# A change to a kernel

A Trainium2 kernel in raw Bass. Each change is traced through the code before it is run; then its result is given, and at the end why.

## The inputs

From the reference program:

~~~python
D_MODEL = 1024
BATCH = 1
SEQ = 512
DEPTH = 2
CHUNK = 64
D_MIX = D_MODEL
HEAD_DIM = 64
N_Q_HEADS = 8
N_KV_HEADS = 2
GQA_GROUP = N_Q_HEADS // N_KV_HEADS
D_ATTN = N_Q_HEADS * HEAD_DIM
D_KV = N_KV_HEADS * HEAD_DIM
WINDOW = 128
WINDOW_CHUNKS = WINDOW // CHUNK
ROPE_THETA = 10000.0
D_LRU = D_MIX - D_ATTN
LRU_BLOCKS = 8
LRU_BLOCK_DIM = D_LRU // LRU_BLOCKS
LRU_CONV_WIDTH = 4
LRU_C = 8.0
D_IN_PROJ = D_ATTN + 2 * D_KV + 2 * D_LRU
D_FF = 3 * D_MODEL
FFN_CONV_WIDTH = 3
N_MOD = 6
NORM_EPS = 1e-6
MASK_VALUE = -1e30
kernel_name = "hybrid_swa_sink_rglru_convffn_sandwich_adaln"
~~~

The reference program's inputs, by name, type and shape:

~~~text
x: float32 [1, 512, 1024]
c: float32 [1, 1024]
positions: int32 [1, 512]
ada_w: float32 [2, 1024, 6144]
ada_b: float32 [2, 6144]
mix_pre_g: float32 [2, 1024]
mix_post_g: float32 [2, 1024]
w_in: float32 [2, 1024, 1792]
attn_sinks: float32 [2, 8]
lru_conv_w: float32 [2, 4, 512]
lru_conv_b: float32 [2, 512]
lru_w_a: float32 [2, 8, 64, 64]
lru_b_a: float32 [2, 512]
lru_w_x: float32 [2, 8, 64, 64]
lru_b_x: float32 [2, 512]
lru_lambda: float32 [2, 512]
grp_g_attn: float32 [2, 512]
grp_g_lru: float32 [2, 512]
w_out: float32 [2, 1024, 1024]
ffn_pre_g: float32 [2, 1024]
ffn_post_g: float32 [2, 1024]
ffn_w_up: float32 [2, 1024, 6144]
ffn_conv_w: float32 [2, 3, 6144]
ffn_conv_b: float32 [2, 6144]
ffn_w_down: float32 [2, 3072, 1024]
~~~

## The kernel

This version passes the check below. Parts that the changes do not touch are left out, as marked.

~~~python
import numpy as np
import concourse.bass as bass
from concourse import mybir
from contextlib import ExitStack
P = 128
DEPTH, SEQ, D = 2, 512, 1024
CHUNK, HD, NQ, NKV = 64, 64, 8, 2
D_ATTN, D_LRU = 512, 512
DFF = 3072
EPS = 1e-6
MASK = -1e30
THETA = 10000.0
KT = D // P
AT, LT = D_ATTN // P, D_LRU // P
QT = SEQ // P
PAIRS = DFF // P
GROUPS = PAIRS // KT
PROJ = ["k"] + ["q"] * AT + ["v"] + ["x"] * LT + ["g"] * LT
NPROJ = len(PROJ)
NOUT = KT
GSTEP = 3 * KT
NCH = NPROJ + NOUT + GROUPS * GSTEP
NMOD = 6
CONVW = 4
FCONV = 3
HEADS = [j + half * AT for j in range(AT) for half in range(2)]
COLS = {}
# ... lines 28 to 52 left out
        self.sem, self.n, self.marks = sem, 0, 0
# ... lines 54 to 57 left out
GRP = 6
SLOTS_W = 6
PE_SHIFT = (1, 3, 5, 7)
SLAB = GRP * P
HALF = SEQ // 2
BACK = 2
def build(nc, A):
# ... lines 65 to 67 left out
    with ctx:
# ... lines 69 to 78 left out
        def sem(name):
            return ctx.enter_context(nc.semaphore(name))
# ... lines 81 to 84 left out
        I = sb("I", [P, 4, SEQ])
# ... lines 86 to 88 left out
        xc = at("xc", [P, 4, SEQ], stage_at + (KT + 4) * SEQ * 4)
# ... lines 90 to 102 left out
        gw = sb("gw", [P, 2 * LT, P])
        ones = sb("ones", [P, P])
        ident = sb("ident", [P, P])
        R = sb("R", [P, 4, SEQ])
# ... lines 107 to 122 left out
        ps = ctx.enter_context(nc.psum_tensor("ps", [P, 8 * SEQ], fp32))
        def bank(b, n=1):
            return ps[:, b * SEQ:(b + n) * SEQ]
        def xt(j):
            return x[:, j * SEQ:(j + 1) * SEQ]
        def yt(j):
            return y[:, j * SEQ:(j + 1) * SEQ]
# ... lines 130 to 150 left out
        RING = [n for n in range(DEPTH * NCH) if n not in SIDE]
        def ring_next(n, ahead):
            at_ = RING.index(n) + ahead
# ... lines 154 to 174 left out
        def block_pair(n, kt):
            if n < GRP:
                at_ = slice(kt * SLAB + n * P, kt * SLAB + (n + 1) * P)
# ... lines 178 to 202 left out
        bias2 = tiny[:, 72:88].rearrange("p (l c) -> p l c", l=DEPTH)
        sqo = [sb("sqo0", [P, SEQ])[:, :], sb("sqo1", [P, SEQ])[:, :], sq[:, :], ssq]
        nil = sb("nil", [P, P], fp32r)
        last_sq = sqo[0:2]
# ... lines 207 to 211 left out
        chunk_done, half_done = sem("chunk_done"), sem("half_done")
# ... lines 213 to 225 left out
        ssq_ready, cols_ready, sd_ready = sem("ssq_ready"), sem("cols_ready"), sem("sd_ready")
        rs_ready, rb_ready = sem("rs_ready"), sem("rb_ready")
        post_summed, post_cols, post_sd = sem("post_summed"), sem("post_cols"), sem("post_sd")
        post_rs, post_rb = sem("post_rs"), sem("post_rb")
        fac_ready, last_ready, y_scaled = sem("fac_ready"), sem("last_ready"), sem("y_scaled")
        x_half, xsq_ready, x_summed = sem("x_half"), sem("xsq_ready"), sem("x_summed")
        x_cols, x_sd, x_rs, x_rb = sem("x_cols"), sem("x_sd"), sem("x_rs"), sem("x_rb")
        sq_ready, sq_used = sem("sq_ready"), sem("sq_used")
# ... lines 234 to 239 stand in the diff
        swap_ready, v_pad = sem("swap_ready"), sem("v_pad")
        gate_mm, gates_done, aT_ready, b2_ready = sem("gate_mm"), sem("gates_done"), sem("aT_ready"), sem("b2_ready")
        root_ready, gated_ready, drive_ready = sem("root_ready"), sem("gated_ready"), sem("drive_ready")
        vw_mm, vw_ready = sem("vw_mm"), sem("vw_ready")
        s_mm, s_sub, s_exp, p_ready = sem("s_mm"), sem("s_sub"), sem("s_exp"), sem("p_ready")
        pt_mm, pt_copied, o_mm, o_squared = sem("pt_mm"), sem("pt_copied"), sem("o_mm"), sem("o_squared")
        gelu_ready, l_ready, lsq_ready = sem("gelu_ready"), sem("l_ready"), sem("lsq_ready")
        out_copied = sem("out_copied")
        p_base, p_taps, p_gelu, p_mul = sem("p_base"), sem("p_taps"), sem("p_gelu"), sem("p_mul")
        pair_hi, dn_half = sem("pair_hi"), sem("dn_half")
# ... lines 250 to 257 left out
        def pair_done(l, stage, h, i):
            if h == 0:
                return half_done, halves_before(l, stage) + i + 1
            first = [0, NPROJ, FFN0, NCH - GRP][stage]
            return chunk_done, l * NCH + first + 2 * i + 2
        def pair_bank(h, i):
            return bank([[0, 1, 2, 6], [3, 4, 5, 7]][h][i])
        def part_of(h):
            return slice(h * HALF, (h + 1) * HALF)
        STAT_BANK = [0, 4]
        POST_BANK = [1, 7]
        X_BANK = [6, 7]
        def norm_half(l, k, h):
            return 2 * (2 * l + k) + h + 1
        def folded(l, k, h):
            return h == 0 or (k == 1 and l == DEPTH - 1)
# ... lines 274 to 283 left out
        def two_heads(two, w):
            first = two * 2 * SEQ + w * P
            return y[:, first:first + P]
        def turned(j, n, h):
            first = j // 2 * 2 * SEQ + h * SEQ + j % 2 * CHUNK
# ... lines 289 to 298 left out
        GATE_BANKS = (2, 3)
# ... lines 300 to 307 left out
        FIRST_X = PROJ.index("x")
# ... lines 309 to 341 left out
        def _(sp):
# ... lines 343 to 354 left out
            sp.dma_start(gw[:, :, :], A["gw"][0]).then_inc(gw_in, 16)
# ... lines 356 to 387 left out
            for l in range(DEPTH):
                for i in range(NCH):
# ... lines 390 to 393 left out
                    if i in (NPROJ - 1, NCH - KT - 1):
                        first = l * NCH + (NPROJ + NOUT if i == NPROJ - 1 else NCH) - 2
# ... lines 396 to 408 left out
        def _(pool):
# ... lines 410 to 425 left out
            def link(ins):
                W.mark(ins)
                pool.wait_ge(pool_self, W.n)
# ... lines 429 to 465 left out
        def _(act):
# ... lines 467 to 476 left out
            def sd_step(m, src, dim, groups=1):
                act.wait_ge(cols_ready, m + 1)
                nc.scalar.activation(sd8[:, 0:groups * QT], src[:, 0:groups * QT], ACT.Sqrt, bias=eps,
                                     scale=1.0 / dim).then_inc(sd_ready, 1)
# ... lines 481 to 484 left out
            def post_root(l, k, h):
                at_ = slice(2 * h, 2 * h + 2)
# ... lines 487 to 492 left out
            def x_squares(l, k, h, q):
                act.wait_ge(x_half, 2 * (norm_half(l, k, h) - 1) + q + 1)
                nc.scalar.activation(xsq[q].rearrange("p (j t) -> p j t", j=4), x4[:, 4 * q:4 * q + 4, part_of(h)],
                                     ACT.Square).then_inc(xsq_ready, 1)
            def x_root(l, k, h):
                act.wait_ge(x_cols, norm_half(l, k, h))
                nc.scalar.activation(sdx[:, 2 * h:2 * h + 2], bank(STAT_BANK[h])[:, 2:4], ACT.Sqrt, bias=eps,
                                     scale=1.0 / D).then_inc(x_sd, 1)
            def hi_half(l, k, h, j):
                bias = mod[:, l * NMOD + 3, :] if k == 0 else mod[:, (l + 1) * NMOD, :]
                act.wait_ge(tmp_ready, h_ready(l, k, h, j))
                if j >= 4 and h == 0:
                    act.wait_ge(chunk_done, l * NCH + (NPROJ + NOUT if k == 0 else NCH))
                nc.scalar.activation(hH[:, j, part_of(h)], yt(j)[:, part_of(h)], ACT.Identity,
                                     bias=bias[:, j:j + 1], scale=1.0).then_inc(hi_ready, 1)
            act.wait_ge(consts, 2)
            nc.scalar.activation(nil[:, :], ones[:, :], ACT.Copy, scale=0.0).then_inc(nil_ready, 1)
            act.wait_ge(early_in, 48)
            nc.scalar.activation(ctmp, craw, ACT.Exp, scale=-1.0).then_inc(c_exp, 1)
            part = KT * SEQ // 4
            for h in range(4):
                act.wait_ge(x_in[h], 16)
                nc.scalar.activation(presq[h], x[:, h * part:(h + 1) * part], ACT.Square).then_inc(presq_ready, 1)
# ... lines 516 to 521 left out
            nc.scalar.activation(sp2[:, :, :], sp1[:, :, :], ACT.Exp, scale=-1.0).then_inc(sp_exp, 1)
            fetch_sqrt()
            sd_step(0, bank(7), D)
            def rope_tables():
# ... lines 526 to 531 left out
                nc.scalar.activation(cosT[:, :], cosT[:, :], ACT.Identity, bias=ones[:, 0:1],
                                     scale=-2.0).then_inc(rope_ready, 1)
            for kt in range(KT):
# ... lines 535 to 540 left out
                nc.scalar.activation(hH[:, kt, :], rt(kt), ACT.Identity, bias=mod[:, 0, kt:kt + 1],
                                     scale=1.0).then_inc(hi_ready, 1)
            split_step(GRP)
            def in_swaps(l, h, i):
                if i < 2:
                    cols = slice(0, 2 * HALF)
                else:
                    cols = slice(0, HALF)
                act.wait_ge(*pair_done(l, IN_, h, i))
                if rope_no(l, h, i) > 2:
                    act.wait_ge(rope_done, rope_no(l, h, i) - 2)
                if i == 2:
                    if h == 0:
                        act.wait_ge(v_pad, l + 1)
                    nc.scalar.activation(vT[:, CHUNK + h * HALF:CHUNK + (h + 1) * HALF],
                                         pair_bank(h, i)[:, HALF:2 * HALF], ACT.Copy).then_inc(v_copied, 1)
                for q4 in range(4):
                    o = q4 ^ 1
                    last = nc.scalar.activation(swaps[rope_no(l, h, i) % 2][32 * q4:32 * q4 + 32, cols],
                                                pair_bank(h, i)[32 * o:32 * o + 32, cols], ACT.Copy)
                last.then_inc(swap_ready, 1)
            for l in range(DEPTH):
                B = l * NCH
                par_l = par[:, l, :]
                def x_bias(j):
                    act.wait_ge(chunk_done, B + FIRST_X + j + 1)
                    nc.scalar.activation(xc[:, j, :], bank(in_bank(FIRST_X + j)), ACT.Identity, bias=pcol(l, "lcb", j),
                                         scale=pcol(l, "lcw", (CONVW - 1) * LT + j)).then_inc(x_base, 1)
                def gate_out(j):
                    act.wait_ge(chunk_done, B + FIRST_G + j + 1)
                    act.wait_ge(gated_ready, l * LT + j + 1)
                    if j < LT - 1:
                        nc.scalar.activation(xc[:, j, :], bank(in_bank(FIRST_G + j)), ACT.Copy).then_inc(g_copied, 1)
                    else:
                        nc.scalar.activation(xc[:, j, :], bank(in_bank(FIRST_G + j)),
                                             ACT.Gelu_apprx_tanh).then_inc(g_copied, 1)
                        fetch_sqrt()
                def gelus():
                    xcf = xc[:, 0:LT - 1, :].rearrange("p a b -> p (a b)")
# ... lines 580 to 584 left out
                                         ACT.Copy).then_inc(vw_ready, 1)
                def gate_tanhs(j):
                    act.wait_ge(sp_ready, 1)
                    act.wait_ge(ada_used, UNIT0 + 4)
# ... lines 589 to 594 stand in the diff
                                                    bias=bias2[rows, l, LT + j:LT + j + 1], scale=0.5)
                    last.then_inc(gates_done, 1)
                def decays(j):
                    self_wait()
                    rate, half_log = nspl[:, l, j:j + 1], spl[:, l, j:j + 1]
                    S.mark(nc.scalar.activation(Adec[:, j, :], R[:, j, :], ACT.Exp, bias=rate, scale=rate))
                    self_wait()
                    nc.scalar.activation(R[:, j, :], R[:, j, :], ACT.Tanh, bias=half_log,
                                         scale=half_log).then_inc(aT_ready, 1)
                def root():
                    act.wait_ge(b2_ready, (l + 1) * LT)
                    nc.scalar.activation(Rf, Rf, ACT.Sqrt, scale=0.25).then_inc(root_ready, 1)
                def exps(t):
                    act.wait_ge(s_sub, l * QT + t + 1)
                    if t >= 2:
                        act.wait_ge(pt_mm, l * QT + t - 1)
                    nc.scalar.activation(es[t % 2], es[t % 2], ACT.Exp)
                    for s in range(NQ):
                        cols = slice(s * P, (s + 1) * P)
                        last = nc.scalar.activation(scores[t % 2][:, cols], bank(0, 2)[:, cols], ACT.Exp,
                                                    bias=mx[t % 2][:, s:s + 1], scale=HD ** -0.5,
                                                    accum_out=den[t % 2][:, s:s + 1])
                    last.then_inc(s_exp, 1)
                def copy_pt(t):
                    act.wait_ge(pt_mm, l * QT + t + 1)
                    if t >= 2:
                        act.wait_ge(o_mm, l * QT + t - 1)
                    nc.scalar.activation(probsT[t % 2], bank(4, 2), ACT.Copy).then_inc(pt_copied, 1)
                def square_out(t):
                    act.wait_ge(o_mm, l * QT + t + 1)
                    nc.scalar.activation(sqo[t], bank(O_BANK), ACT.Square).then_inc(o_squared, 1)
# ... lines 626 to 630 left out
                def lru_square(j):
                    act.wait_ge(l_ready, l * LT + j + 1)
                    nc.scalar.activation(I[:, j, :], yt(AT + j), ACT.Square).then_inc(lsq_ready, 1)
                def lru_high(j):
                    act.wait_ge(lru_tmp, lru_no(l, j))
                    nc.scalar.activation(mH[:, AT + j, :], yt(AT + j), ACT.Copy).then_inc(lru_hi, 1)
                def out_evict(h, i):
# ... lines 638 to 644 left out
                    else:
                        nc.scalar.activation(last_sq[h], pair_bank(h, i), ACT.Square).then_inc(last_ready, 1)
# ... lines 647 to 849 left out
                if l + 1 < DEPTH:
                    act.dma_start(gw[:, :, :], A["gw"][l + 1]).then_inc(gw_in, 16)
# ... lines 852 to 857 left out
                for g in range(GROUPS):
                    for c in range(GRP if g == 0 else 0, 2 * KT):
# ... lines 860 to 867 left out
                        act.wait_ge(chunk_done, n + 1)
                        col = g * KT + p + (c % 2) * PAIRS
                        nc.scalar.activation(
                            R[:, c % 4, :], bank(up_bank(u)), ACT.Identity,
                            bias=par_l[:, COLS["fcb"] + col:COLS["fcb"] + col + 1],
                            scale=pcol(l, "fcw", 2 * 2 * PAIRS + col)).then_inc(f_base, 1)
                        if c % 2:
                            act.wait_ge(f_mul, f_no(l, u) // 2)
                            nc.scalar.activation(mH[:, p, :], I[:, 2 + p % 2, :], ACT.Copy).then_inc(act_hi, 1)
# ... lines 877 to 882 left out
                D0 = B + down_no(GROUPS - 1, 0)
                N0 = B + NCH
                def scale(j, part):
                    if l == DEPTH - 1:
                        nc.scalar.activation(scaled[j // 4][:, j % 4, part], yt(j)[:, part], ACT.Copy,
                                             scale=fac[:, l, 3, j:j + 1]).then_inc(y_scaled, 1)
# ... lines 889 to 897 left out
                scale(0, slice(0, SEQ))
                scale(1, slice(0, SEQ))
                def down_squares(h, i):
                    act.wait_ge(dn_half, l * 6 + 3 * h + i + 1)
                    src = y4[:, 2 + 2 * i:4 + 2 * i, part_of(h)]
                    two = lambda t: t.rearrange("p (j t) -> p j t", j=2)
                    if i == 0:
                        nc.scalar.activation(two(sum_of[h]), src, ACT.Square)
                    elif i == 1:
                        s = 1 + h
                        act.wait_ge(sq_used, add_no(l, 1, s) - 2)
                        nc.scalar.activation(two(sqb[add_no(l, 1, s) % 2]), src, ACT.Square).then_inc(sq_ready, 1)
                    else:
                        nc.scalar.activation(two(last_sq[h]), src, ACT.Square).then_inc(last_ready, 1)
                    scale(2 + 2 * i, part_of(h))
                    scale(3 + 2 * i, part_of(h))
                split_step(N0)
                down_squares(0, 0)
                split_step(N0 + 1)
                down_squares(0, 1)
# ... lines 918 to 925 stand in the diff
                split_step(N0 + 2)
                x_squares(l, 1, 0, 0)
                split_step(N0 + 3)
# ... lines 929 to 931 left out
                hi_half(l, 1, 0, 0)
                hi_half(l, 1, 0, 1)
                down_squares(1, 2)
                hi_half(l, 1, 0, 2)
                hi_half(l, 1, 0, 3)
                hi_half(l, 1, 0, 4)
                post_root(l, 1, 1)
                hi_half(l, 1, 0, 5)
                split_step(N0 + 4)
                hi_half(l, 1, 0, 6)
                hi_half(l, 1, 0, 7)
# ... lines 943 to 957 stand in the diff
            V = Tally(dve_self)
            TT, TS, STT = nc.vector.tensor_tensor, nc.vector.tensor_scalar, nc.vector.scalar_tensor_tensor
            def self_wait():
                dve.wait_ge(dve_self, V.n)
            def link(ins):
                V.mark(ins)
                self_wait()
            def lo_chunk(n):
                if n is None or n >= DEPTH * NCH:
                    return
                dve.wait_ge(w_hi, w_no(n))
                TT(low_of(n), raw_of(n), high_of(n).bitcast(fp32), ALU.subtract).then_inc(w_lo, 1)
# ... lines 970 to 990 left out
            def factors(l, which):
# ... lines 992 to 996 left out
                elif which == 1:
                    TT(fac[:, l, which, :], m, g, ALU.mult).then_inc(fac_ready, 1)
# ... lines 999 to 1001 left out
            def add_square(l, k, s, h):
                dve.wait_ge(sq_ready, add_no(l, k, s))
                TT(sum_of[h], sum_of[h], sqb[add_no(l, k, s) % 2], ALU.add).then_inc(sq_used, 1)
                dve.wait_ge(sq_used, add_no(l, k, s))
            def all_added(l, k, h):
                if folded(l, k, h):
                    first = sum_of[h][:, 0:HALF]
# ... lines 1009 to 1012 left out
            def post_recip(l, k, h):
                dve.wait_ge(post_sd, norm_half(l, k, h))
                at_ = slice(2 * h, 2 * h + 2)
                nc.vector.reciprocal(rsp[:, at_], sdp[:, at_]).then_inc(post_rs, 1)
            def x_update(l, k, h, q):
                dve.wait_ge(post_rb, norm_half(l, k, h))
                if k == 0:
                    dve.wait_ge(out_copied, l * KT + 4 * h + 4)
                xs, ys = x4[:, 4 * q:4 * q + 4, part_of(h)], y4[:, 4 * q:4 * q + 4, part_of(h)]
                rb = bank(POST_BANK[h])[:, 0:HALF]
                final = k == 1 and l == DEPTH - 1
                if final:
                    ys = scaled[q][:, :, part_of(h)]
# ... lines 1026 to 1033 left out
                if final and h:
                    for j in range(2):
                        two = slice(2 * j, 2 * j + 2)
                        TT(xs[:, two, :], xs[:, two, :], ys[:, two, :], ALU.add).then_inc(x_half, 1)
                else:
                    TT(xs, xs, ys, ALU.add).then_inc(x_half, 1)
            def x_fold(l, k, h, q):
                dve.wait_ge(xsq_ready, 2 * (norm_half(l, k, h) - 1) + q + 1)
                TT(xsq[q][:, 0:2 * HALF], xsq[q][:, 0:2 * HALF], xsq[q][:, 2 * HALF:], ALU.add).then_inc(x_summed, 1)
            def x_recip(l, k, h):
                dve.wait_ge(x_sd, norm_half(l, k, h))
                at_ = slice(2 * h, 2 * h + 2)
                nc.vector.reciprocal(rsx[:, at_], sdx[:, at_]).then_inc(x_rs, 1)
            def tmp_half(l, k, h, j):
                gains = fac[:, l, 2, :] if k == 0 else fac[:, l + 1, 0, :]
                dve.wait_ge(x_rb, norm_half(l, k, h))
                dve.wait_ge(x_half, 2 * (norm_half(l, k, h) - 1) + j // 4 + 1)
                STT(out=yt(j)[:, part_of(h)], in0=xt(j)[:, part_of(h)], scalar=gains[:, j:j + 1],
                    in1=bank(X_BANK[h])[:, 0:HALF], op0=ALU.mult, op1=ALU.mult).then_inc(tmp_ready, 1)
            def lo_half(l, k, h, j):
                bias = mod[:, l * NMOD + 3, :] if k == 0 else mod[:, (l + 1) * NMOD, :]
# ... lines 1055 to 1082 left out
            for kt in range(KT):
# ... lines 1084 to 1109 left out
                TT(slab_of(wL, kt), slab_of(raw, kt), slab_of(wH, kt).bitcast(fp32), ALU.subtract).then_inc(slab_lo, 1)
# ... lines 1111 to 1119 left out
            def rope(l, h, i):
                wide = 2 if i < 2 else 1
                cols = slice(0, wide * HALF)
                r = rope_no(l, h, i)
                t1 = [scr[:, SEQ:SEQ + wide * HALF], R[:, 3, 0:wide * HALF]][r % 2]
                t2 = swaps[r % 2][:, cols]
                turn = lambda table: table[:, part_of(h)].unsqueeze(1).broadcast_to([P, wide, HALF])
                both = lambda t: t.rearrange("p (j t) -> p j t", j=wide)
                dve.wait_ge(swap_ready, r)
                V.mark(TT(both(t1), both(pair_bank(h, i)[:, cols]), turn(cosT), ALU.mult))
                link(TT(both(t2), both(t2), turn(sinT), ALU.mult))
                if i == 0:
                    TT(kd[:, CHUNK + h * HALF:CHUNK + (h + 1) * HALF], t1[:, 0:HALF], t2[:, 0:HALF], ALU.add)
                    windows = lambda t: t[:, HALF:].rearrange("p (w q) -> p w q", w=4)
                    TT(turned(0, 1, h), windows(t1), windows(t2), ALU.add).then_inc(rope_done, 1)
                elif i == 1:
                    windows = lambda t: t.rearrange("p (j w q) -> p j w q", j=2, w=4)
                    TT(turned(1, 2, h), windows(t1), windows(t2), ALU.add).then_inc(rope_done, 1)
                else:
                    windows = lambda t: t.rearrange("p (w q) -> p w q", w=4)
                    TT(turned(3, 1, h), windows(t1), windows(t2), ALU.add).then_inc(rope_done, 1)
            for l in range(DEPTH):
                B = l * NCH
# ... lines 1143 to 1151 left out
                def softmax(t):
                    m8, e8 = mx[t % 2], es[t % 2]
                    sink = par_l[:, COLS["sink"]:COLS["sink"] + NQ]
                    dve.wait_ge(s_mm, l * QT + t + 1)
# ... lines 1156 to 1162 left out
                    TT(e8, sink, m8, ALU.add).then_inc(s_sub, 1)
                def normalise(t):
                    sc = scores[t % 2].rearrange("p (s k) -> p s k", s=NQ)
                    e8, d8 = es[t % 2], den[t % 2]
                    dve.wait_ge(s_exp, l * QT + t + 1)
                    link(TT(d8, d8, e8, ALU.add))
                    link(nc.vector.reciprocal(d8, d8))
                    TT(sc, sc, d8.unsqueeze(2).broadcast_to([P, NQ, P]), ALU.mult).then_inc(p_ready, 1)
                def taps(j):
                    acc = bank(in_bank(FIRST_X + j))
                    dve.wait_ge(x_base, l * LT + j + 1)
                    for k in range(CONVW - 2, -1, -1):
                        back = CONVW - 1 - k
                        ins = STT(out=xc[:, j, back:], in0=acc[:, 0:SEQ - back],
# ... lines 1177 to 1180 left out
                    ins.then_inc(taps_done, 1)
                def drives(j):
# ... lines 1183 to 1185 left out
                    link(TS(Adec[:, j, :], R[:, j, :], -1.0, 1.0, ALU.mult, ALU.add))
                    STT(out=R[:, j, :], in0=Adec[:, j, :], scalar=1.0, in1=R[:, j, :],
                        op0=ALU.add, op1=ALU.mult).then_inc(b2_ready, 1)
                def gated(j):
                    dve.wait_ge(gates_done, l * LT + j + 1)
                    STT(out=I[:, j, :], in0=I[:, j, :], scalar=1.0, in1=xc[:, j, :],
                        op0=ALU.add, op1=ALU.mult).then_inc(gated_ready, 1)
                def drive(j):
                    dve.wait_ge(root_ready, l + 1)
                    dve.wait_ge(gated_ready, l * LT + j + 1)
                    TT(I[:, j, :], I[:, j, :], R[:, j, :], ALU.mult).then_inc(drive_ready, 1)
                def scan(j):
                    dve.wait_ge(drive_ready, l * LT + j + 1)
                    nc.vector.tensor_tensor_scan(yt(AT + j), Adec[:, j, :], I[:, j, :], 0.0,
                                                 ALU.mult, ALU.add).then_inc(scan_done, 1)
                def product(j):
                    if j < LT - 1:
                        dve.wait_ge(gelu_ready, l + 1)
                    else:
# ... lines 1205 to 1210 stand in the diff
                    for j in range(AT):
# ... lines 1212 to 1217 stand in the diff
                    TT(ratio, sd8[:, 0:QT], rs8[:, QT:2 * QT], ALU.mult).then_inc(rs_ready, 1)
                    V.mark(STT(out=eps_a, in0=sd8[:, 0:QT], scalar=EPS * D, in1=sd8[:, 0:QT], op0=ALU.mult, op1=ALU.mult))
                def lru_scaled(j):
                    dve.wait_ge(rb_ready, l + 2)
                    STT(out=yt(AT + j), in0=yt(AT + j), scalar=pcol(l, "g_lru", j), in1=bank(7),
                        op0=ALU.mult, op1=ALU.mult).then_inc(lru_tmp, 1)
                def lru_low(j):
                    dve.wait_ge(lru_hi, lru_no(l, j))
                    TT(mL[:, AT + j, :], yt(AT + j), mH[:, AT + j, :].bitcast(fp32), ALU.subtract).then_inc(lru_lo, 1)
                O0 = B + NPROJ
                if l == 0:
# ... lines 1229 to 1236 left out
                    rope(l, 0, 0)
# ... lines 1238 to 1310 left out
                else:
                    rope(l, 1, 0)
# ... lines 1313 to 1316 left out
                    rope(l, 1, 1)
                    rope(l, 1, 2)
# ... lines 1319 to 1323 left out
                    lo_chunk(B + 11)
                    taps(1)
                    normalise(1)
# ... lines 1327 to 1332 stand in the diff
                    drives(1)
                    normalise(2)
                    taps(3)
                    lo_chunk(B + 13)
                    softmax(3)
                    lo_chunk(O0)
                    gated(1)
                    lo_chunk(O0 + 1)
# ... lines 1341 to 1346 stand in the diff
                    lo_chunk(O0 + 2)
                    lo_chunk(O0 + 3)
                    drive(0)
# ... lines 1350 to 1355 stand in the diff
                    product(1)
                    drive(3)
                    scan(2)
                    lo_chunk(O0 + 4)
                    product(2)
# ... lines 1361 to 1367 stand in the diff
                    lru_scaled(2)
                    lru_low(0)
                    lru_low(1)
# ... lines 1371 to 1376 left out
                def pair_taps(h, p):
                    dve.wait_ge(p_base, l * 6 + 3 * h + p + 1)
                    at_ = h * HALF
                    for back in (1, BACK):
                        for c in (2 * p, 2 * p + 1):
                            col = p + (c % 2) * PAIRS
                            w = pcol(l, "fcw", (2 - back) * 2 * PAIRS + col)
                            buf, acc = R[:, c % 4, :], pair_bank(h, p)[:, (c % 2) * HALF:(c % 2 + 1) * HALF]
                            if h:
                                V.mark(STT(out=buf[:, at_:at_ + back], in0=edge[:, c, BACK - back:BACK], scalar=w,
                                           in1=buf[:, at_:at_ + back], op0=ALU.mult, op1=ALU.add))
                            ins = STT(out=buf[:, at_ + back:at_ + HALF], in0=acc[:, 0:HALF - back], scalar=w,
# ... lines 1389 to 1396 left out
                    ins.then_inc(p_taps, 1)
# ... lines 1398 to 1402 left out
                def pair_low(h, p):
# ... lines 1404 to 1407 left out
                    ins = TT(mL[:, p, part_of(h)], I[:, 2 + p % 2, part_of(h)], mH[:, p, part_of(h)].bitcast(fp32),
                             ALU.subtract)
                    if h:
                        ins.then_inc(act_lo, 1)
# ... lines 1412 to 1490 left out
                for g in range(GROUPS):
                    for c in range(GRP if g == 0 else 0, 2 * KT):
# ... lines 1493 to 1497 left out
                        buf, acc = R[:, c % 4, :], bank(up_bank(u))
# ... lines 1499 to 1504 left out
                        if c % 2:
                            dve.wait_ge(f_gelu, f_no(l, u) // 2)
                            dve.wait_ge(f_taps, f_no(l, u))
                            TT(I[:, 2 + p % 2, :], I[:, p % 2, :], buf, ALU.mult).then_inc(f_mul, 1)
# ... lines 1509 to 1515 left out
                    for j in range(KT):
                        n = B + down_no(g, j)
                        dve.wait_ge(chunk_done, n + 1)
                        acc = bank(4 + j % 2)
                        if g == 0:
                            nc.vector.tensor_copy(yt(j), acc).then_inc(dn_read, 1)
                        else:
                            TT(yt(j), acc, yt(j), ALU.add).then_inc(dn_read, 1)
                        lo_chunk(ring_next(n, SLOTS_W - 1))
                        units(down_no(g, j))
                D0 = B + down_no(GROUPS - 1, 0)
                N0 = B + NCH
                last_l = l == DEPTH - 1
                def down_full(j):
                    dve.wait_ge(chunk_done, D0 + j + 1)
                    TT(yt(j), bank(4 + j % 2), yt(j), ALU.add).then_inc(dn_read, 1)
                def down_half(h, i):
                    dve.wait_ge(*pair_done(l, DOWN_, h, i))
                    ys = y4[:, 2 + 2 * i:4 + 2 * i, part_of(h)]
                    TT(ys, pair_bank(h, i).rearrange("p (j t) -> p j t", j=2), ys, ALU.add).then_inc(dn_half, 1)
                down_full(0)
                lo_chunk(D0 + 5)
                down_full(1)
                lo_chunk(D0 + 6)
                lo_chunk(D0 + 7)
                factors(l, 3)
                dve.wait_ge(sq_ready, add_no(l, 1, 0))
                TT(sum_full, sum_full, sqb[add_no(l, 1, 0) % 2], ALU.add).then_inc(sq_used, 1)
                dve.wait_ge(sq_used, add_no(l, 1, 0))
                lo_chunk(N0)
                down_half(0, 0)
                lo_chunk(N0 + 1)
                down_half(0, 1)
                add_square(l, 1, 1, 0)
                all_added(l, 1, 0)
                down_half(0, 2)
                if last_l:
                    post_recip(l, 1, 0)
                    down_half(1, 0)
                    x_update(l, 1, 0, 0)
                    down_half(1, 1)
# ... lines 1557 to 1563 stand in the diff
                    continue
                factors(l + 1, 0)
                post_recip(l, 1, 0)
                down_half(1, 0)
# ... lines 1568 to 1570 left out
                down_half(1, 1)
# ... lines 1572 to 1580 left out
                down_half(1, 2)
# ... lines 1582 to 1606 left out
                tmp_half(l, 1, 1, 2)
                lo_half(l, 1, 1, 1)
                tmp_half(l, 1, 1, 3)
                lo_half(l, 1, 1, 2)
# ... lines 1611 to 1624 stand in the diff
            def mm(out, a, b, start, stop, **kw):
                return nc.tensor.matmul(out, a, b, start=start, stop=stop, **kw)
            def tile_products(acc, n, hi_, lo_, ready=None, midway=None):
                pe.wait_ge(w_lo, w_no(n))
                for kt in range(KT):
# ... lines 1630 to 1632 left out
                    if ready:
                        hi_sem, hi_value, lo_sem, lo_value = ready(kt)
                        pe.wait_ge(hi_sem, hi_value)
                        mm(acc, a, hi_[:, kt, :], kt == 0, False)
                        mm(acc, al, hi_[:, kt, :], False, False)
                        pe.wait_ge(lo_sem, lo_value)
                        last = mm(acc, a, lo_[:, kt, :], False, kt == KT - 1)
                        continue
                    mm(acc, a, hi_[:, kt, :], kt == 0, False)
                    mm(acc, a, lo_[:, kt, :], False, False)
                    last = mm(acc, al, hi_[:, kt, :], False, kt == KT - 1)
                last.then_inc(chunk_done, 1)
            def pair_mm(out, a, b, start, stop):
                return nc.tensor.matmul(out, a, b, start=start, stop=stop, skip_group_check=True)
            def half_products(acc, n, h, hi_, lo_, kts, opens, closes, ready=None):
                for kt in kts:
                    a, al = block_pair(n, kt)
                    first = opens and kt == kts[0]
# ... lines 1651 to 1665 left out
            def finish(last, h, c):
                if h:
                    last.then_inc(chunk_done, 1)
# ... lines 1669 to 1726 left out
            def norm_cols():
# ... lines 1728 to 1730 left out
                last.then_inc(cols_ready, 1)
            def part_mm(out, a, b, start, stop):
                return nc.tensor.matmul(out, a, b, start=start, stop=stop, skip_group_check=True)
            def half_sums(h, at_, src, opens, closes, parts=2):
                for t in range(2):
                    for g in range(parts):
                        first = g * HALF + t * P
# ... lines 1738 to 1745 left out
            def post_early(l, k, h):
                pe.wait_ge(post_summed, norm_half(l, k, h))
# ... lines 1748 to 1750 left out
                if k == 1 and not folded(l, k, h):
                    for t in range(2):
                        first = h * HALF + t * P
                        part_mm(bank(STAT_BANK[h])[:, t:t + 1], sum_full[:, first:first + P], ones[:, 0:1],
                                False, False)
            def post_final(l, k, h):
                pe.wait_ge(last_ready, norm_half(l, k, h))
                half_sums(h, 0, last_sq[h], False, True).then_inc(post_cols, 1)
            def post_spread(l, k, h):
                pe.wait_ge(post_rs, norm_half(l, k, h))
                half_spread(POST_BANK[h], h, rsp).then_inc(post_rb, 1)
            def x_early(l, k, h):
                pe.wait_ge(x_summed, 2 * norm_half(l, k, h) - 1)
                half_sums(h, 2, xsq[0], True, False)
            def x_final(l, k, h):
                pe.wait_ge(x_summed, 2 * norm_half(l, k, h))
                half_sums(h, 2, xsq[1], False, True).then_inc(x_cols, 1)
            def x_spread(l, k, h):
                pe.wait_ge(x_rs, norm_half(l, k, h))
# ... lines 1770 to 1786 left out
            for kt in range(KT):
                last = mm(bank(6, 2)[:, kt * P:(kt + 1) * P], csil[:, kt:kt + 1].broadcast_to([P, P]), ident[:, :],
                          True, True)
            last.then_inc(csil_mm, 1)
            for h in range(2):
                for i in range(GRP // 2):
                    mm(pair_bank(h, i), nil[:, :], nil[:, 0:1].broadcast_to([P, SEQ]), True, True)
# ... lines 1794 to 1797 left out
            for l in range(DEPTH):
                B = l * NCH
                def gates(j):
                    ba, bx = GATE_BANKS
                    pe.wait_ge(taps_done, l * LT + j + 1)
                    if j == 0:
                        pe.wait_ge(gw_in, 16 * (l + 1))
# ... lines 1805 to 1810 stand in the diff
                        last = mm(bank(bx)[other, :], gw[rows, LT + j, rows], xc[rows, j, :], True, True)
                    last.then_inc(gate_mm, 1)
                def values(h):
                    pe.wait_ge(v_copied, 2 * l + h + 1)
                    pe.wait_ge(rope_done, rope_no(l, h, 2) if h == 0 else rope_no(l, h, 0))
                    for w in range(4):
                        first = (4 * h + w) * CHUNK
                        last = nc.tensor.transpose(bank(VALUE_BANK[h])[:, w * P:(w + 1) * P],
                                                   vT[:, first:first + P], ident[:, :])
                    last.then_inc(vw_mm, 1)
                def scores_mm(t):
                    pe.wait_ge(rope_done, rope_no(l, t // 2, 2))
                    if t:
                        pe.wait_ge(s_exp, l * QT + t)
                    for half in range(2):
                        w = (2 * t + half) * CHUNK
                        for two in range(AT // 2):
                            for kv in range(NKV):
                                at_, s = HD * kv, score_tile(half, kv, two)
                                last = mm(bank(0, 2)[:, s * P:(s + 1) * P],
# ... lines 1831 to 1833 left out
                def probs_transposed(t):
                    pe.wait_ge(p_ready, l * QT + t + 1)
                    if t == 0:
                        pe.wait_ge(rope_done, (l + 1) * GRP)
                    else:
                        pe.wait_ge(attn_lo, l * QT + t)
# ... lines 1840 to 1843 left out
                def outputs_mm(t):
                    pe.wait_ge(pt_copied, l * QT + t + 1)
# ... lines 1846 to 1855 left out
                def in_tile(i, part):
# ... lines 1857 to 1863 left out
                    acc = bank(in_bank(i))
                    for kt in range(part * KT // 2, (part + 1) * KT // 2):
                        a, al = block_pair(B + i, kt)
                        mm(acc, a, hH[:, kt, :], kt == 0, False)
                        mm(acc, a, hL[:, kt, :], False, False)
                        last = mm(acc, al, hH[:, kt, :], False, kt == KT - 1)
                    if part:
                        last.then_inc(chunk_done, 1)
                O0, U0 = B + NPROJ, B + FFN0
                lru_ready = lambda kt: (lru_hi, lru_no(l, kt - AT), lru_lo, lru_no(l, kt - AT))
                def attn_products(h, c):
                    if c == 0:
                        if h == 0:
                            pe.wait_ge(s_exp, (l + 1) * QT)
                            pe.wait_ge(gates_done, (l + 1) * LT)
                        pe.wait_ge(attn_hi, l * QT + 2 * h + 2)
                        pe.wait_ge(attn_lo, l * QT + 2 * h + 2)
                    if h == 0:
                        pe.wait_ge(w_lo, w_no(O0 + c))
                    half_products(pair_acc(h, c // 2, c), O0 + c, h, mH, mL, range(AT), c % 2 == 0, False)
                def open_cols():
# ... lines 1885 to 1890 stand in the diff
                                  final and j == AT - 1)
                    if final:
                        last.then_inc(cols_ready, 1)
                def lru_cols(j, final=False):
                    pe.wait_ge(lsq_ready, l * LT + j + 1)
                    for t in range(QT):
                        last = mm(bank(6)[:, QT + t:QT + t + 1], I[:, j, t * P:(t + 1) * P], ones[:, 0:1], False,
# ... lines 1898 to 1903 stand in the diff
                    in_tile(6, 1)
                    in_tile(7, 0)
                    in_tile(7, 1)
# ... lines 1907 to 1958 left out
                else:
# ... lines 1960 to 1993 left out
                    attn_cols(0)
                    probs_transposed(3)
                    attn_products(0, 1)
# ... lines 1997 to 2011 stand in the diff
                    attn_products(1, 2)
                    attn_products(1, 3)
                    attn_products(1, 4)
                    attn_products(1, 5)
                for h in range(2):
                    if h:
                        post_early(l, 0, 0)
                    for c in range(GRP):
                        acc, n = pair_acc(h, c // 2, c), O0 + c
                        split = KT - 1 if h and c == 1 else AT
                        if split > AT:
                            half_products(acc, n, h, mH, mL, range(AT, split), False, False)
                            post_spread(l, 0, 0)
                        last = half_products(acc, n, h, mH, mL, range(split, KT), False, c % 2 == 1,
                                             lru_ready if h == 0 and c == 0 else None)
                        finish(last, h, c)
                        if h and c == 0:
                            post_final(l, 0, 0)
                        if h and c == GRP - 1:
                            x_early(l, 0, 0)
                    for c in range(GRP, NOUT):
                        acc, n = pair_acc(h, c // 2, c), O0 + c
# ... lines 2034 to 2076 left out
                D0 = B + down_no(GROUPS - 1, 0)
                for h in range(2):
                    for c in range(2, KT):
                        i = c // 2 - 1
                        if h == 0:
                            pe.wait_ge(w_lo, w_no(D0 + c))
                            if c == 2:
                                pe.wait_ge(f_taps, f_no(l, 2 * PAIRS - 1))
                        elif c == 4:
                            pe.wait_ge(dn_read, dn_no(l, GROUPS - 1, 1))
                        acc, n = pair_acc(h, i, c), D0 + c
                        split = KT // 2 + 1 if h and c == 2 else KT // 2
                        if h and c == 2:
                            post_early(l, 1, 0)
                        half_products(acc, n, h, mH, mL, range(split), True, False)
                        if h and c == 2:
                            post_final(l, 1, 0)
                        if h and c == 6 and l + 1 < DEPTH:
                            x_early(l, 1, 0)
                        if h and c == 7 and l + 1 < DEPTH:
                            x_spread(l, 1, 0)
                        last = half_products(acc, n, h, mH, mL, range(split, KT), False, True)
                        finish(last, h, c)
                        if h and c == 2:
                            post_spread(l, 1, 0)
                        if h and c == 6 and l + 1 < DEPTH:
                            x_final(l, 1, 0)
                if l + 1 < DEPTH:
# ... lines 2105 to 2111 stand in the diff
    return np.swapaxes(a.reshape(*a.shape[:-1], a.shape[-1] // P, P), -1, -2)
def kernel(**inputs):
    import concourse.bacc as bacc
    from concourse.bass_utils import run_bass_kernel_spmd
    a = {k: np.asarray(v) for k, v in inputs.items()}
    L = DEPTH
# ... lines 2118 to 2150 left out
    gw = np.zeros((L, P, 2 * LT, P), np.float32)
# ... lines 2152 to 2189 left out
~~~

## The check

Each version is built for the chip and then run in the instruction-level simulator with its race detector on. The run must end, and the outputs must be finite and agree with the reference within bounds. A version can fail by a data race, a semaphore race, a deadlock, NaN or inf, wrong values, a read of memory that it has not written, or a refusal by the build. The simulator fills memory that was never written with NaN and refuses most reads of bytes that still belong to an earlier tile.

## Change 1, to the kernel above

~~~diff
--- before.py
+++ after.py
@@ -234,6 +234,7 @@
         tmp_ready, hi_ready, lo_ready = sem("tmp_ready"), sem("hi_ready"), sem("lo_ready")
         scan_done = sem("scan_done")
         attn_hi, attn_lo = sem("attn_hi"), sem("attn_lo")
+        lru_folded, o_folded = sem("lru_folded"), sem("o_folded")
         lru_tmp, lru_hi, lru_lo = sem("lru_tmp"), sem("lru_hi"), sem("lru_lo")
         x_base, taps_done, rope_done = sem("x_base"), sem("taps_done"), sem("rope_done")
         v_copied, g_copied = sem("v_copied"), sem("g_copied")
@@ -589,6 +590,10 @@
                     act.wait_ge(gate_mm, l * LT + j + 1)
                     ba, bx = GATE_BANKS
                     S.mark(nc.scalar.activation(R[:, j, :], bank(ba), ACT.Tanh, bias=bias2[:, l, j:j + 1], scale=0.5))
+                    if l == 0:
+                        nc.scalar.activation(I[:, j, :], bank(bx), ACT.Tanh, bias=bias2[:, l, LT + j:LT + j + 1],
+                                             scale=0.5).then_inc(gates_done, 1)
+                        return
                     for b in range(2):
                         rows, other = block_rows(b), block_rows(1 - b)
                         last = nc.scalar.activation(I[rows, j, :], bank(bx)[other, :], ACT.Tanh,
@@ -918,8 +923,14 @@
                 down_squares(0, 2)
                 post_root(l, 1, 0)
                 if l == DEPTH - 1:
-                    for i in range(3):
+                    for i in range(2):
                         down_squares(1, i)
+                    for c in (KT - 2, KT - 1):
+                        at_ = (c % 2) * HALF
+                        act.wait_ge(dn_half, l * 6 + 6 + c % 2)
+                        nc.scalar.activation(last_sq[1][:, at_:at_ + HALF], yt(c)[:, part_of(1)],
+                                             ACT.Square).then_inc(last_ready, 1)
+                        scale(c, part_of(1))
                     post_root(l, 1, 1)
                     continue
                 down_squares(1, 0)
@@ -943,15 +954,11 @@
                 split_step(N0 + 5)
                 x_squares(l, 1, 1, 0)
                 x_squares(l, 1, 1, 1)
+                in_swaps(l + 1, 0, 0)
                 x_root(l, 1, 1)
-                for j in range(4):
+                for j in range(KT):
                     hi_half(l, 1, 1, j)
-                in_swaps(l + 1, 0, 0)
-                hi_half(l, 1, 1, 4)
-                hi_half(l, 1, 1, 5)
                 in_swaps(l + 1, 0, 1)
-                hi_half(l, 1, 1, 6)
-                hi_half(l, 1, 1, 7)
                 in_swaps(l + 1, 0, 2)
         @block.vector
         def _(dve):
@@ -1205,6 +1212,10 @@
                         dve.wait_ge(g_copied, (l + 1) * LT)
                     dve.wait_ge(scan_done, l * LT + j + 1)
                     TT(yt(AT + j), yt(AT + j), xc[:, j, :], ALU.mult).then_inc(l_ready, 1)
+                def attn_fold(t):
+                    dve.wait_ge(o_squared, l * QT + t + 1)
+                    link(TT(sqo[t][:, 0:2 * P], sqo[t][:, 0:2 * P], sqo[t][:, 2 * P:4 * P], ALU.add))
+                    TT(sqo[t][:, 0:P], sqo[t][:, 0:P], sqo[t][:, P:2 * P], ALU.add).then_inc(o_folded, 1)
                 def attn_low(t):
                     dve.wait_ge(attn_hi, l * QT + t + 1)
                     at_ = slice(t * P, (t + 1) * P)
@@ -1212,6 +1223,13 @@
                         last = STT(out=mL[:, j, at_], in0=bank(O_BANK)[:, j * P:(j + 1) * P], scalar=pcol(l, "g_attn", j),
                                    in1=mH[:, j, at_].bitcast(fp32), op0=ALU.mult, op1=ALU.subtract)
                     last.then_inc(attn_lo, 1)
+                def lru_fold(j):
+                    dve.wait_ge(lsq_ready, l * LT + j + 1)
+                    ins = TT(I[:, 0, :], I[:, 0, :], I[:, j, :], ALU.add)
+                    if j < LT - 1:
+                        link(ins)
+                    else:
+                        ins.then_inc(lru_folded, 1)
                 def ratio_step():
                     dve.wait_ge(sd_ready, l + 2)
                     link(nc.vector.reciprocal(rs8[:, 0:2 * QT], sd8[:, 0:2 * QT]))
@@ -1327,6 +1345,7 @@
                     taps(2)
                     softmax(2)
                     attn_low(0)
+                    attn_fold(0)
                     gated(0)
                     drives(0)
                     lo_chunk(B + 12)
@@ -1341,6 +1360,7 @@
                     drives(2)
                     gated(2)
                     attn_low(1)
+                    attn_fold(1)
                     normalise(3)
                     drives(3)
                     gated(3)
@@ -1350,6 +1370,7 @@
                     drive(1)
                     drive(2)
                     attn_low(2)
+                    attn_fold(2)
                     scan(0)
                     scan(1)
                     product(0)
@@ -1361,7 +1382,11 @@
                     scan(3)
                     product(3)
                     lo_chunk(O0 + 5)
+                    lru_fold(1)
                     attn_low(3)
+                    attn_fold(3)
+                    lru_fold(2)
+                    lru_fold(3)
                     ratio_step()
                     lru_scaled(0)
                     lru_scaled(1)
@@ -1557,7 +1582,10 @@
                     x_update(l, 1, 0, 1)
                     add_square(l, 1, 2, 1)
                     all_added(l, 1, 1)
-                    down_half(1, 2)
+                    for c in (KT - 2, KT - 1):
+                        dve.wait_ge(chunk_done, D0 + c + 1)
+                        ys = yt(c)[:, part_of(1)]
+                        TT(ys, pair_bank(1, 2)[:, (c % 2) * HALF:(c % 2 + 1) * HALF], ys, ALU.add).then_inc(dn_half, 1)
                     post_recip(l, 1, 1)
                     x_update(l, 1, 1, 0)
                     x_update(l, 1, 1, 1)
@@ -1611,14 +1639,14 @@
                 tmp_half(l, 1, 1, 4)
                 lo_half(l, 1, 1, 3)
                 tmp_half(l, 1, 1, 5)
-                rope(l + 1, 0, 0)
                 lo_half(l, 1, 1, 4)
                 tmp_half(l, 1, 1, 6)
                 lo_half(l, 1, 1, 5)
                 tmp_half(l, 1, 1, 7)
-                rope(l + 1, 0, 1)
                 lo_half(l, 1, 1, 6)
                 lo_half(l, 1, 1, 7)
+                rope(l + 1, 0, 0)
+                rope(l + 1, 0, 1)
                 rope(l + 1, 0, 2)
         @block.tensor
         def _(pe):
@@ -1805,6 +1833,10 @@
                         pe.wait_ge(vw_ready, 2 * l + 2)
                     else:
                         pe.wait_ge(gates_done, l * LT + j)
+                    if l == 0:
+                        mm(bank(ba), gw[:, j, :], xc[:, j, :], True, True)
+                        mm(bank(bx), gw[:, LT + j, :], xc[:, j, :], True, True).then_inc(gate_mm, 1)
+                        return
                     for b in range(2):
                         rows, other = block_rows(b), block_rows(1 - b)
                         mm(bank(ba)[rows, :], gw[rows, j, rows], xc[rows, j, :], True, True)
@@ -1885,6 +1917,10 @@
                     pe.wait_ge(g_copied, l * LT + LT - 1)
                     mm(bank(6)[:, 0:2 * QT], nil[:, :], nil[:, 0:2 * QT], True, False)
                 def attn_cols(t, final=False):
+                    if l == 1:
+                        pe.wait_ge(o_folded, t + 1)
+                        mm(bank(6)[:, t:t + 1], sqo[t][:, 0:P], ones[:, 0:1], False, False)
+                        return
                     pe.wait_ge(o_squared, l * QT + t + 1)
                     for j in range(AT):
                         last = mm(bank(6)[:, t:t + 1], sqo[t][:, j * P:(j + 1) * P], ones[:, 0:1], False,
@@ -1898,6 +1934,12 @@
                                   final and t == QT - 1)
                     if final:
                         last.then_inc(cols_ready, 1)
+                def lru_total():
+                    pe.wait_ge(lru_folded, 1)
+                    for t in range(QT):
+                        last = mm(bank(6)[:, QT + t:QT + t + 1], I[:, 0, t * P:(t + 1) * P], ones[:, 0:1], False,
+                                  t == QT - 1)
+                    last.then_inc(cols_ready, 1)
                 if l == 0:
                     first_group()
                     in_tile(6, 0)
@@ -1997,15 +2039,12 @@
                     attn_products(0, 2)
                     attn_cols(1)
                     outputs_mm(3)
-                    lru_cols(0)
                     attn_products(0, 3)
-                    lru_cols(1)
                     attn_cols(2)
                     attn_products(0, 4)
                     attn_cols(3)
-                    lru_cols(2)
-                    lru_cols(3, True)
                     attn_products(0, 5)
+                    lru_total()
                     attn_products(1, 0)
                     norm_spread(1 + l, 7, ratio)
                     attn_products(1, 1)
@@ -2105,7 +2144,13 @@
                     next_group(B + NCH, l, 1, statistics(1))
                 else:
                     post_early(l, 1, 1)
-                    post_final(l, 1, 1)
+                    for c in range(2):
+                        pe.wait_ge(last_ready, norm_half(l, 1, 1) + c)
+                        for t in range(2):
+                            first = c * HALF + t * P
+                            last = part_mm(bank(STAT_BANK[1])[:, t:t + 1], last_sq[1][:, first:first + P],
+                                           ones[:, 0:1], False, c == 1)
+                    last.then_inc(post_cols, 1)
                     post_spread(l, 1, 1)
 def columns(a):
     a = np.asarray(a)
~~~

### Trace

1. Hunks in order.
- Two new semaphores, `lru_folded` and `o_folded`.
- ACT `gate_tanhs`, l=0: one 128-row Tanh from `bank(bx)` into `I[:, j, :]`.
- ACT, last layer: `down_squares(1, 2)` becomes two steps for chunks 6 and 7, using `dn_half`, `last_sq[1]` and `last_ready`.
- ACT, l=0 tail: `in_swaps(l + 1, 0, 0)` moves ahead of `x_root`; the other two follow the `hi_half` calls.
- DVE: new `attn_fold` on `sqo[t]` and new `lru_fold` on `I[:, 0, :]`, called in the l=1 branch.
- DVE, last layer: `down_half(1, 2)` becomes two adds, each waiting on its own chunk.
- DVE, l=0 tail: the ropes move after the `lo_half` calls.
- PE `gates`, l=0: two full matmuls.
- PE `attn_cols`, l=1: one matmul. `lru_total` replaces the `lru_cols` calls.
- PE tail, last layer: `post_final` becomes two column passes.

2. Gates, l=0. Could the full 128x128 product mix blocks? The host array begins as `gw = np.zeros((L, P, 2 * LT, P), np.float32)`, and the old matmuls used only `gw[rows, j, rows]` and `gw[rows, LT + j, rows]`. If the left-out filling lines write only those blocks, the off-diagonal part adds zero. The old form put the bx result in `other` rows and ACT read `bank(bx)[other, :]` back into `rows`. The new form keeps rows on both sides, with `bias2[:, l, LT + j:...]` on the same rows. Output is 512 fp32, one bank. `gate_mm` and `gates_done` still rise by one per j, and the R Tanh keeps its `S.mark`. The early returns skip only the replaced block. Consistent.

3. `attn_fold(t)`. `dve.wait_ge(o_squared, l * QT + t + 1)` covers the ACT write of `sqo[t]`. The first add leaves 256 columns and `link` waits for it; the second leaves 128 and raises `o_folded`. It is called only for l=1, so the values are 1..4. PE waits for `t + 1` and multiplies `sqo[t][:, 0:P]` by ones, which is the sum over four tiles. In-place adds have equal start and step on both sides. Shapes and counts agree.

4. `lru_fold`. Does I[:,0] hold its square before `lru_fold(1)`? `lsq_ready >= l*LT+2` implies squares 0 and 1 on ACT's FIFO. The calls j=1,2,3 are ordered by `link`, and the last raises `lru_folded` to 1. `lru_total` waits for that, uses `I[:, 0, ...]` for four column blocks, and increments `cols_ready` once, as `lru_cols(3, True)` did. The removed `lsq_ready` wait is carried by the DVE fold. `attn_cols(3)` needs fold 3, issued after `attn_low(3)`; `outputs_mm(3)` already stands before it on PE. `lru_total` follows `attn_products(0, 5)`, whose `w_lo` comes from `lo_chunk(O0 + 5)`, issued before `lru_fold(1)`. No cycle among the printed lines. ACT's order of `square_out` and `lru_square` is left out.

5. Moved swaps and ropes at l=0. `rope_no` 7, 8 and 9 would need `rope_done` 5, 6 and 7. The third swap stands after everything rope 7 needs from ACT, and the ropes keep their order. Could ACT's early `in_swaps(1,0,0)` block `x_root`, which PE needs for `x_spread`? It waits for half 0 of the next group's first pair. The order inside `next_group` and `statistics` is left out, so no finding rests on it.

6. Last layer, counts first. l=1: DVE has raised `dn_half` to 6+5=11 by the end of `down_half(1, 1)`. Chunk 6 makes 12 and chunk 7 makes 13; ACT waits for `6 + 6 + 0 = 12` and 13. `norm_half(1,1,1)` is 2*3+1+1=8, so the two ACT squares bring `last_ready` to 8 and 9, and PE waits for 8 and then 9. ACT writes columns 0:256 and then 256:512 of `last_sq[1]`; PE reads `c * HALF + t * P` to match. Values and numbers hold.

7. Last layer, banks. What does PE do when DVE takes chunk 6? The old wait was `pair_done(l, DOWN_, 1, 2)`, that is `chunk_done >= l*NCH + (NCH-6) + 4 + 2`: both chunks of the pair complete. The new first wait is `dve.wait_ge(chunk_done, D0 + 6 + 1)`, one chunk less, since D0 counts the last eight chunks. The read is `pair_bank(1, 2)[:, 0:HALF]`, and `[3, 4, 5, 7][2]` gives bank 5.
Chunk 7 has `i = 7 // 2 - 1 = 2`, so `acc = pair_acc(1, 2, 7)`. The body of `pair_acc` is left out, but DVE's second add takes chunk 7 from `pair_bank(1, 2)[:, HALF:2 * HALF]`, which fixes its place: bank 5, the upper 256 columns, all partitions.

8. Does anything hold PE between chunks 6 and 7? In the loop at h=1, c=6, `finish(last, h, c)` raises `chunk_done`. The following `x_final` has `l + 1 < DEPTH`, false here. At c=7 the `w_lo` wait is only for h=0, the `dn_read` wait only for c=4, and `x_spread` is again false for l=1. `half_products(..., range(split), True, False)` follows with no `ready`. No printed wait names `dn_half`, and PE has no other reason to stop. So PE begins writing bank 5 columns 256:512 as the `chunk_done` it just raised releases DVE to read columns 0:256.

9. Are disjoint columns enough? The Trainium skill's PSUM page says that a TensorE write and a VectorE access to one bank and one 32-partition quadrant collide even at disjoint columns; the guard must be by bank, not address. Both cover all four quadrants of bank 5. Chunk 7's group is many matmuls of 256 columns, so the accesses overlap unless DVE is late. DVE's preceding work could delay it on one schedule, but no semaphore orders the pair. The old wait for the whole pair was what separated them.

10. Remaining places. PE's new column passes write bank 4 (`STAT_BANK[1]`), and `post_root` waits for `post_cols`; DVE then uses bank 5. Chunk 7's own read follows `D0 + 8`, when PE has left bank 5. These close.

11. Forecast: the folds, the gates and the counts hold as printed. The fault met is the read of bank 5 for chunk 6 while chunk 7's matmuls write the same bank, unordered; a PSUM bank conflict should be reported in layer 1. A hang in the unseen `next_group` order is only possible.

Verdict before the run: it fails with a data race (chance of passing: 17 in 100).

### Result

The version failed with a data race.

~~~text
PsumBankConflict: PSUM bank conflict (core 0): DVE READ(ps) and the earlier PE WRITE(ps) both use PSUM bank 5, partitions 0-31, and nothing orders them: the earlier instruction is PE instruction #6192 and engine DVE is only synchronized with PE instructions through #6168.
Prior Instruction I-11602 :  PE Matmult out=[dt.float32@ps_set+2816:[[4096, 128], [1, 256]]] in=[dt.float32r@sb_mH_49_set+3840:[[4096, 128], [1, 256]], dt.float32r@sb_hL_59_set+2944:[[4096, 128], [1, 128]]] start_tensor_calc=False stop_tensor_calc=True tile_size=(128, 128) tile_position=(0, 0)  update:S[chunk_done]++1
Current Instruction I-4702 : DVE TensorTensor wait:S[chunk_done]>=187 out=[dt.float32@sb_y_51_set+3328:[[4096, 128], [1, 256]]] in=[dt.float32@ps_set+2560:[[4096, 128], [1, 256]], dt.float32@sb_y_51_set+3328:[[4096, 128], [1, 256]]] op=AluOpType.add  update:S[dn_half]++1
~~~

## Trying a fix

Steps 7 to 9 found it: `chunk_done` 187 is chunk 6, and PE #6192, 24 matmuls after #6168, closes chunk 7 at `ps+2816` beside the read at `ps+2560`, both bank 5. Reading chunk 6 early with no added wait on PE needs separate banks here; bank 2 is already drained through `dn_half` and `last_ready`.

~~~diff
--- before.py
+++ after.py
@@ -1586,5 +1586,6 @@
                         dve.wait_ge(chunk_done, D0 + c + 1)
                         ys = yt(c)[:, part_of(1)]
-                        TT(ys, pair_bank(1, 2)[:, (c % 2) * HALF:(c % 2 + 1) * HALF], ys, ALU.add).then_inc(dn_half, 1)
+                        src = pair_bank(1 if c == KT - 2 else 0, 2)[:, (c % 2) * HALF:(c % 2 + 1) * HALF]
+                        TT(ys, src, ys, ALU.add).then_inc(dn_half, 1)
                     post_recip(l, 1, 1)
                     x_update(l, 1, 1, 0)
@@ -2125,4 +2126,6 @@
                             pe.wait_ge(dn_read, dn_no(l, GROUPS - 1, 1))
                         acc, n = pair_acc(h, i, c), D0 + c
+                        if h and c == KT - 1 and l == DEPTH - 1:
+                            acc = pair_acc(0, i, c)
                         split = KT // 2 + 1 if h and c == 2 else KT // 2
                         if h and c == 2:
~~~

Chunk 7 now goes to bank 2, so the chunk 6 read of bank 5 meets no PE write. `down_half(0, 2)` raises `dn_half` to 9, ACT then raises `last_ready` to 7, and PE waits for that in `post_final(l, 1, 0)` before chunk 7. No count changes. The risks are a left-out use of bank 2, the left-out body of `half_products`, or a later fault in the last column passes; all look small. Chance of passing: 88 in 100.

The patched version passed the check.

The passing run confirms that, with chunk 7 in bank 2, nothing else in the check fails; the patched version was not run on a chip. The patch cures the fault: the two accesses no longer share a bank, no wait is added, and chunk 6 is still read early. It gives up bank 2 for chunk 7. That place rests on the left-out body of `pair_acc`, with the h=0 loop and `down_half(0, 2)` as printed support. No printed line shows another such place.

## Why change 1 failed

The deciding rule is the Trainium skill's on PSUM, which the simulator enforces here: two engines in one bank and quadrant collide even at disjoint columns. Before the change, `down_half(1, 2)` waited through `pair_done` for 94 + 88 + 4 + 2 = 188, after chunk 7, and so protected both halves of the pair. A chip would be harmed whenever the two overlap in time, with an error and wrong data read (not run).

The trace in hindsight. The forecast was right. Steps 7 to 9 decided it: one `chunk_done` less, both chunks in one bank, and no wait on PE between them. Step 8's "No printed wait names `dn_half`" is true only of PE's waits: ACT's `down_squares` and its new chunk steps wait for it. That chain, through `last_ready`, is what lets the patched version reuse bank 2.

Step 7 inferred chunk 7's place, since the body of `pair_acc` is left out; the message confirms it. Step 8 relied on the partly unseen `half_products`; the message confirms that nothing orders the pair. Step 10's "DVE then uses bank 5" is true only of the time of PE's column passes. Both DVE reads of bank 5 come before `post_cols`, since the last pass waits through `last_ready` 9 and `dn_half` 13; after `post_root`, the `x_update` calls read bank 7. The step also rested on the left-out body of `post_root`, and steps 2 and 5 left unseen code open (the filling of `gw`, the order in `next_group`). The patched version keeps those edits, so the check raises nothing there.

To carry over. When a wait for a pair of matmul groups is split so that the first can be read early, check whether the second group still writes the same PSUM bank and quadrants; disjoint columns do not separate TensorE from VectorE or ScalarE.
